# A change to a kernel

A Trainium2 kernel in Tile. Each change is traced through the code before it is run; then its result is given, and at the end why.

## The inputs

From the reference program:

~~~python
D_MODEL = 1024
BATCH = 1
SEQ = 1024
DEPTH = 1
DEC_BATCH = 8
DEC_SEQ = 8
PAST_LEN = 8192
PAGE_SIZE = 128
GROUP_W = D_MODEL // 4
MIX_W = 4 * GROUP_W
RET_HEADS = 4
RET_DK = GROUP_W // RET_HEADS
RET_DV = GROUP_W // RET_HEADS
RET_CHUNK = 64
ROPE_BASE = 10000.0
HG_HEADS = 4
HG_DK = GROUP_W // HG_HEADS
HG_DV = GROUP_W // HG_HEADS
HG_CHUNK = 16
HG_MIN_FORGET = 1e-30
SSD_HEADS = 4
SSD_HEADDIM = GROUP_W // SSD_HEADS
SSD_GROUPS = 2
SSD_STATE = 128
SSD_CONV = 4
SSD_CHUNK = 128
SSD_CONV_DIM = GROUP_W + 2 * SSD_GROUPS * SSD_STATE
S5_CH = 16
S5_GROUPS = GROUP_W // S5_CH
S5_STATE = 64
D_FF = 4 * D_MODEL
IN_COLS = 8 * GROUP_W + GROUP_W + SSD_CONV_DIM + SSD_HEADS + GROUP_W
EPS = 1e-6
kernel_name = 'hybrid_retention_hgrn2_ssd_s5_step'
_first_inputs = setup_inputs
_narrow_inputs = setup_inputs
~~~

The reference program's inputs, by name, type and shape:

~~~text
x_prompt: float32 [1, 1024, 1024]
x_sample: float32 [8, 8, 1024]
state_ret: float32 [1, 8, 4, 64, 64]
state_hgrn: float32 [1, 8, 4, 64, 64]
state_ssd: float32 [1, 8, 4, 128, 64]
state_ssd_conv: float32 [1, 8, 3, 768]
state_s5_re: float32 [1, 8, 16, 64]
state_s5_im: float32 [1, 8, 16, 64]
norm_mix: float32 [1, 1024]
w_in: float32 [1, 1024, 3332]
w_out: float32 [1, 1024, 1024]
hg_lb_logits: float32 [1, 256]
ssd_conv_w: float32 [1, 4, 768]
ssd_conv_b: float32 [1, 768]
ssd_dt_bias: float32 [1, 4]
ssd_a_log: float32 [1, 4]
ssd_d: float32 [1, 4]
ssd_norm: float32 [1, 256]
s5_a_re: float32 [1, 16, 64]
s5_a_im: float32 [1, 16, 64]
s5_log_dt: float32 [1, 16]
s5_b_re: float32 [1, 16, 64, 16]
s5_b_im: float32 [1, 16, 64, 16]
s5_c_re: float32 [1, 16, 16, 64]
s5_c_im: float32 [1, 16, 16, 64]
s5_d: float32 [1, 256]
s5_glu_w: float32 [1, 256, 256]
s5_glu_b: float32 [1, 256]
norm_mlp: float32 [1, 1024]
w_up: float32 [1, 1024, 4096]
w_down: float32 [1, 4096, 1024]
norm_final: float32 [1024]
~~~

## The kernel

This version passes the check below. Parts that the changes do not touch are left out, as marked.

~~~python
import math
from contextlib import ExitStack
import numpy as np
import concourse.bass as bass
import concourse.tile as tile
from concourse import mybir
from concourse._compat import with_exitstack
F32 = mybir.dt.float32
F32R = mybir.dt.float32r
I32 = mybir.dt.int32
U8 = mybir.dt.uint8
AF = mybir.ActivationFunctionType
OP = mybir.AluOpType
AX = mybir.AxisListType
PSUM = bass.MemoryType.PSUM
DRAM = bass.MemoryType.DRAM
NT = 1088
NP = 1024
TILES = [(t * 128, 128) for t in range(8)] + [(1024, 64)]
# ... lines 20 to 26 stand in the diff
IN_COLS = 3332
LOG_GAMMA = [math.log(1.0 - 2.0 ** (-5.0 - h)) for h in range(4)]
SEQ = ('qqqiiiiiii', 'BBBBiiBvvvBBvBvvBvvvBkkkkAAkkskkkxCxsBxxxsxxxxAsAAxxAssxxxxsAxxsAxxAAA', 'ooCoooooCooCCoCCooooooCooCoooCoooCooooooopppppppppCppppppppppppppppppppppppp')
ORDER = ([8, 0, 1, 2, 3, 4, 5, 6, 7], [0, 1, 2, 3, 4, 5, 6, 7, 8])
RW = 'tile'
PE_, PX_, PW_ = 2000, 0, 2000
BA, BT, BP = 2, 2, 2
NW, NSO, NSG = 9, 6, 2
RINGS = {'it': 4, 'scT': 2, 'qk': 2, 'ps': 2, 'qpk': 2, 'kh': 2, 'kst': 2, 'p0': 1, 'qh': 2, 'os': 2, 'sq': 1, 'mixt': 1,
         'ox': 1, 'S': 2, 'xbc': 2, 'qz': 2, 'z': 2, 'e': 2, 'smk': 1, 'v1': 1, 'v2': 1, 'xd': 1, 'btk': 1, 'y': 2,
         'csq': 1, 'cmix': 1, 'cox': 1, 'ST': 2}
NPL = 2
# ... lines 39 to 41 left out
def constants():
    c = {}
    p = np.arange(128)
    ident = np.eye(128, dtype=np.float32)
# ... lines 46 to 55 left out
    for t, (t0, n) in enumerate(TILES):
# ... lines 57 to 70 left out
    for pr in range(2):
        for par in range(2):
            g8[64 * par:64 * par + 64, pr] = math.exp(8 * LOG_GAMMA[2 * pr + par])
            g8[64 * par:64 * par + 64, 2 + pr] = math.exp(1024 * LOG_GAMMA[2 * pr + par])
    lev = np.zeros((128, 6, 64), np.float32)
    for i, hh in enumerate((32, 16, 8, 4, 2, 1)):
# ... lines 77 to 87 left out
    c['ident'] = ident
# ... lines 89 to 91 left out
def tile_hybrid_trunk(ctx: ExitStack, tc: tile.TileContext, I, O, C):
    nc = tc.nc
    V, S, G, T = nc.vector, nc.scalar, nc.gpsimd, nc.tensor
    def pool(name, bufs=1, **k):
        return ctx.enter_context(tc.tile_pool(name=name, bufs=bufs, **k))
    pers = pool('pers')
    sm_p = pool('sm', 2)
# ... lines 99 to 101 left out
    ps = psx.enter_context(tc.tile_pool(name='ps', bufs=2, space=PSUM))
    inp = ctx.enter_context(ExitStack())
    wp = inp.enter_context(tc.tile_pool(name='wp', bufs=1))
    st = inp.enter_context(tc.tile_pool(name='st', bufs=2))
    def early(n):
        return tc.high_priority(offset=n) if n >= 0 else tc.high_priority()
    def act(out, in_, func=AF.Copy, **k):
        S.activation(out, in_, func, **k)
    def tt(out, a, b, op, eng=None):
        (eng or V).tensor_tensor(out, a, b, op=op)
    def mul(out, a, b, eng=None):
        tt(out, a, b, OP.mult, eng)
    def add(out, a, b, eng=None):
        tt(out, a, b, OP.add, eng)
    def sub(out, a, b, eng=None):
        tt(out, a, b, OP.subtract, eng)
    def stt(out, a, s, b, op0, op1):
        V.scalar_tensor_tensor(out, a, s, b, op0=op0, op1=op1)
    def ts(out, a, s1, s2=None, op0=OP.mult, op1=None, eng=None):
        if op1 is None:
            (eng or V).tensor_scalar(out, a, s1, None, op0=op0)
        else:
            (eng or V).tensor_scalar(out, a, s1, s2, op0=op0, op1=op1)
    def bc(ap, shape):
        return ap.to_broadcast(shape)
    def rsqrt(out, src, scale, eps, shape):
        p, n = shape
        a = sm_p.tile([128, 16], F32, tag='rsa', name='rsa')[:p, :n]
        y = sm_p.tile([128, 16], F32, tag='rsy', name='rsy')[:p, :n]
        w = sm_p.tile([128, 16], F32, tag='rsw', name='rsw')[:p, :n]
        ts(a, src, scale, eps, OP.mult, OP.add)
        ts(y.bitcast(I32), a.bitcast(I32), -0.5, float(0x5f1ffff9), OP.mult, OP.add)
        mul(w, y, y)
        stt(w, a, -0.703952253 * 0.375, w, OP.mult, OP.mult)
        stt(y, w, 0.703952253 * 0.375 * 2.38924456, y, OP.add, OP.mult)
        mul(w, y, y)
        stt(w, w, 1.0 / 0.140625, a, OP.mult, OP.mult)
        stt(w, w, -10.0 / 3.0, w, OP.add, OP.mult)
        stt(out, w, 5.0, y, OP.add, OP.mult)
# ... lines 141 to 148 left out
    ident = pers.tile([128, 128], F32, name='ident')
    nc.sync.dma_start(ident, C['ident'])
    gate = sm_p.tile([128, 1], F32, name='gate', bufs=1)
# ... lines 152 to 157 left out
    for m in (128, 64, 8, 4, 2, 64, 1, 16):
        cut.append(small[:, o:o + m])
# ... lines 160 to 165 left out
    R1 = pers.tile([128, NT], F32, name='R1')
    gmlp = pers.tile([128, 8], F32, name='gmlp')
    one = pers.tile([128, 1], F32, name='one')
    HH = pers.tile([128, 8, NT], F32R, tag='HH', name='HH', bufs=1)
# ... lines 170 to 182 left out
    def load_x(t):
        t0, n = TILES[t]
        xt = XT[t]
        for hf in range(2):
            pt = ps.tile([128, 4, 128], F32, tag=('tr', 'pm')[hf], name='pt', bufs=2)
            for j in range(4):
                T.transpose(pt[:, j, :n], xt[:n, hf * 512 + j * 128:hf * 512 + (j + 1) * 128], ident[:n, :n])
            hi = HH[:, 4 * hf:4 * hf + 4, t0:t0 + n]
            act(hi, pt[:, :, :n])
            sub(HL[:, 4 * hf:4 * hf + 4, t0:t0 + n], pt[:, :, :n], hi.bitcast(F32))
        s2 = sm_p.tile([128, 2], F32, tag='s2', name='s2')
        junk = sg_('xj', (128, 2, 512), mybir.dt.bfloat16)
        for hf in range(2):
            act(junk[:n, hf], xt[:n, hf * 512:hf * 512 + 512], AF.Square, accum_out=s2[:n, hf:hf + 1])
        add(ss[:n, t:t + 1], s2[:n, 0:1], s2[:n, 1:2])
        rsqrt(rstd[:n, t:t + 1], ss[:n, t:t + 1], 1.0 / 1024, EPS, (n, 1))
        ts(nrstd[:n, t:t + 1], rstd[:n, t:t + 1], -1.0)
    def row_rstd():
        for a in range(0, 9, 4):
            pt = ps.tile([128, 4, 128], F32, tag='tr', name='pt', bufs=BT)
            m = min(4, 9 - a)
            for t in range(a, a + m):
                n = TILES[t][1]
                T.transpose(pt[:, t - a, :n], bc(rstd[:n, t:t + 1], [n, 128]), ident[:n, :n])
            w = sum(TILES[t][1] for t in range(a, a + m))
            act(R1[:, a * 128:a * 128 + w], pt.rearrange('p a b -> p (a b)')[:, :w])
    w_in = I['w_in'].rearrange('o k c -> (o k) c')
    def load_w(*cols):
        n = sum(m for _, m in cols)
        per = 2 if n <= 260 else 1
        out = []
        for k in range(0, 8, per):
# ... lines 215 to 222 left out
            with early(PW_):
                for j in range(per):
# ... lines 225 to 227 left out
                    out.append((hi[:, c], lo[:, c]))
# ... lines 229 to 231 left out
        acc = ps.tile([128, 512], F32, tag='acc', name='acc', bufs=BA)
# ... lines 233 to 240 left out
        acc = ps.tile([128, 512], F32, tag='acc', name='acc', bufs=BA)
# ... lines 242 to 249 left out
    def to_mix(g, t, y, tag):
        t0, n = TILES[t]
        pt = ps.tile([128, 4, 128], F32, tag='tr', name='pt', bufs=BT)
        for j in range(2):
            T.transpose(pt[:, j, :n], y[:n, j * 128:(j + 1) * 128], ident[:n, :n])
# ... lines 255 to 259 left out
    def per_head(ap, n):
        return bc(ap[:, :, None], [n, 4, 64])
# ... lines 262 to 267 left out
        acc = proj_tok(w, t, 512)
# ... lines 269 to 276 left out
        acc = proj_tok(w, t, 260)
# ... lines 278 to 283 left out
    def in_qk(w, t):
# ... lines 285 to 287 left out
        acc = proj_tok(w, t, 512)
        with early(PE_):
# ... lines 290 to 295 left out
            stt(qv[:n], av[:n], rs, bc(tab[:n, 0, :, None], [n, 256, 2]), OP.mult, OP.mult)
            add(qk[:n], qk[:n], tmp[:n].rearrange('p f e -> p (f e)'), eng=G)
            nc.sync.dma_start(scratch('qk', t, (128, 512))[:n], qk[:n])
    def in_qf(w, ci):
        a, n = CHUNKS[ci]
        d = scratch('qfk', ci, (128, 6, 384))
        for m in range(4):
            acc = proj_feat(w, m * 128, ci)
            with early(PE_):
                sg, o = sg_('xr'), so('qf')
                mul(o[:, :n], acc[:, :n], R1[:, a:a + n])
# ... lines 307 to 310 left out
                else:
# ... lines 312 to 314 left out
                    act(o[:, :n], o[:, :n], AF.Identity, scale=oml[:, b:b + 1], bias=low[:, b:b + 1])
# ... lines 316 to 338 left out
                pu = ps.tile([128, 4, 128], F32, tag='tr', name='pt', bufs=BT).rearrange('p a b -> p (a b)')
# ... lines 340 to 357 left out
        for _ in range(2):
# ... lines 359 to 363 left out
        pt = ps.tile([128, 4, 128], F32, tag='tr', name='pt', bufs=BT)
# ... lines 365 to 369 left out
    def group_A():
# ... lines 371 to 373 left out
        def tile_(t):
# ... lines 375 to 379 left out
            pt = ps.tile([128, 4, 128], F32, tag='tr', name='pt', bufs=BT)
# ... lines 381 to 400 left out
            else:
                def fin(h, r, sn, s0, pu):
# ... lines 403 to 410 left out
            for p in range(2):
                if 0 < t < 8:
                    T.matmul(po[:n, p * 128:p * 128 + 128], qT[:, p, :n], SBD[t % 2][:, p, :], start=False, stop=False,
                             skip_group_check=True)
# ... lines 415 to 439 left out
            sq = ring('sq', (128, 256))
# ... lines 441 to 451 left out
    def group_B():
# ... lines 453 to 462 left out
        def tile_(t):
# ... lines 464 to 486 left out
            f0, f1 = halves(f, 1)
            for hh in levels:
# ... lines 489 to 492 left out
                if hh == 1:
                    kh = key
                    mul(qhv, qzr, bc(f1[:, None], [128, 2, 2, nb, hh]))
                    pl, pr = halves(pre, 1)
# ... lines 497 to 501 left out
                else:
                    pl, pr = halves(pre, hh)
# ... lines 504 to 532 left out
            pt = ps.tile([128, 4, 128], F32, tag='tr', name='pt', bufs=BT)
# ... lines 534 to 547 left out
            else:
                def fin(h, r, sn, s0, pu):
# ... lines 550 to 577 left out
            sq = ring('sq', (128, 256))
# ... lines 579 to 589 left out
    def in_xbc():
# ... lines 591 to 600 left out
            pt = ps.tile([128, 4, 128], F32, tag='tr', name='pt', bufs=BT)
# ... lines 602 to 604 left out
        last = st.tile([128, 6, 27], F32, name='c_last', bufs=1)
# ... lines 606 to 642 left out
            pt = ps.tile([128, 4, 128], F32, tag='tr', name='pt', bufs=BT)
# ... lines 644 to 649 left out
    def group_C():
# ... lines 651 to 683 left out
        pb = ps.tile([128, 4, 128], F32, tag='tr', name='pt', bufs=BT).rearrange('p a b -> p (a b)')
# ... lines 685 to 700 left out
        pt = ps.tile([128, 4, 128], F32, tag='tr', name='pt', bufs=BT)
# ... lines 702 to 708 left out
        def tile_(t):
# ... lines 710 to 717 left out
            sc = ps.tile([128, 512], F32, tag='tr', name='c_sc', bufs=2)[:, None]
# ... lines 719 to 729 left out
            pt = ps.tile([128, 4, 128], F32, tag='tr', name='pt', bufs=BT)
# ... lines 731 to 744 left out
            if t == 8:
                def cs(shape):
                    return work['stage'].tile(list(shape), F32, tag='cs', name='cs', bufs=4)
                px = ps.tile([128, 512], F32, tag='tr', name='px', bufs=2)[:, None]
# ... lines 749 to 762 left out
                        pu = ps.tile([128, 4, 128], F32, tag='tr', name='pt', bufs=BT).rearrange('p a b -> p (a b)')
# ... lines 764 to 772 left out
                for p in range(2):
                    T.matmul(po[:64, 256 + p * 128:384 + p * 128], ox[:, p], ident, start=False, stop=False,
                             skip_group_check=True)
# ... lines 776 to 801 left out
            sq = ringc('csq', (128, 256))
# ... lines 803 to 814 left out
    low = pers.tile([128, 2], F32, name='b_low')
    oml = pers.tile([128, 2], F32, name='b_oml')
    def group_D(wu):
# ... lines 818 to 834 left out
        pt = ps.tile([128, 4, 128], F32, tag='tr', name='pt', bufs=BT)
# ... lines 836 to 939 left out
        qr, qi = nt(), nt()
# ... lines 941 to 962 left out
        mul(BB1, b1, gb(qr), eng=G)
        mul(bw, b2, gb(qi), eng=G)
        add(BB1, BB1, bw, eng=G)
        mul(BB2, b2, gb(qr), eng=G)
        mul(bw, b1, gb(qi), eng=G)
        sub(BB2, BB2, bw, eng=G)
# ... lines 969 to 974 left out
            pt = ps.tile([128, 4, 128], F32, tag='tr', name='pt', bufs=BT)
# ... lines 976 to 986 left out
        for i in range(2):
# ... lines 988 to 991 left out
            pt = ps.tile([128, 4, 128], F32, tag='tr', name='pt', bufs=BT)
            T.transpose(pt[:, 0, :], sn, ident)
            x = d2('d_s0', (128, 8, 16))
            act(x.rearrange('p b g -> p (b g)'), pt[:, 0, :])
            s0.append(x)
        ts(s0[1], s0[1], sgn)
        u_d = dram.tile([16, 16, 8, 136], F32, name='u_d')
        for m in range(2):
            uf = work['p'].tile([128, 8, 136], F32, tag='u8', name='d_u', bufs=2)
            for ci, (a, n) in enumerate(CHUNKS):
                acc = proj_feat(wu, m * 128, ci)
                mul(uf[:, :, a // 8:(a + n) // 8].rearrange('p t n -> p n t'),
                    acc[:, :n].rearrange('p (n t) -> p n t', t=8), R1[:, a:a + n].rearrange('p (n t) -> p n t', t=8))
# ... lines 1005 to 1007 left out
        mul(dsk, dsk, bc(dm[:, None, :], [128, 16, 16]), eng=G)
        UT = []
        for q in range(4):
# ... lines 1011 to 1013 left out
            UT.append(uT)
# ... lines 1015 to 1020 left out
        V.tensor_copy(T16c[:, :, 0], E[0][0])
        V.tensor_copy(T16s[:, :, 0], E[0][1])
        V.memset(T8c[:, :, 0], 1.0)
        V.memset(T8s[:, :, 0], 0.0)
        def double(c, s, w, m, e):
            ecb, esb = (bc(x[:, :, None], [128, 16, m]) for x in e)
# ... lines 1027 to 1029 left out
            sub(c[:, :, hi], c[:, :, hi], w[:, :, lo])
# ... lines 1031 to 1038 left out
        V.memset(pwr[:, 0, 7], 1.0)
        V.memset(pwr[:, 1, 7], 0.0)
        for t in range(7):
            act(pwr[:, :, t], pw[:, :, 6 - t])
        def outer(out, a, b, eng=None):
            mul(out, bc(a[:, :, None, :], [128, 4, 8, 16]), bc(b.rearrange('p t g -> p g t')[:, :, :, None], [128, 4, 8, 16]),
                eng=eng)
        def gelu(src, n, dst):
            y2, sg = d2('d_y2', (128, 512)), d2('d_sg', (128, 512))
            act(y2[:n], src[:n], AF.Square)
# ... lines 1049 to 1054 left out
        for q in range(4):
# ... lines 1056 to 1060 left out
            pf = ps.tile([128, 4, 128], F32, tag='tr', name='pt', bufs=BT)
            pk = ps.tile([128, 512], F32, tag='pm', name='d_pk', bufs=BP)
            for g in range(4):
                fg = ft[:, g].rearrange('p t c -> p (t c)')
                T.transpose(pf[:, g, :], fg, ident)
                T.matmul(pk[:, g * 16:g * 16 + 16], fg, C1[:, 4 * q + g], start=g == 0, stop=True, skip_group_check=True)
# ... lines 1067 to 1085 left out
            sub(c1v, c1v, twv)
# ... lines 1087 to 1089 left out
            for g in range(4):
                T.matmul(pw_[:, 0, g * 128:g * 128 + 128], fb[:, g, :128], UT[q][:, g, :128], start=g == 0, stop=True,
                         skip_group_check=True)
                T.matmul(pw_[:, 1, g * 128:g * 128 + 128], fb[:, g, 64:192], UT[q][:, g, :128], start=g == 0, stop=True,
                         skip_group_check=True)
# ... lines 1095 to 1100 left out
            for g in range(4):
                V.tensor_tensor_scan(zz[:, g, 1:129], bc(r8[:, 4 * q + g:4 * q + g + 1], [128, 128]), wt[:, g], 0.0,
# ... lines 1103 to 1114 left out
            for g in range(4):
# ... lines 1116 to 1118 left out
                T.matmul(py[:, c], UT[q][:, g, :128], MM[:, :, g, :], start=g == 0, stop=False, skip_group_check=True)
                T.matmul(py[:, c], cs[:, g, :128], ga, start=False, stop=False, skip_group_check=True)
                T.matmul(py[:, c], sn[:, g, :128], gb_, start=False, stop=True, skip_group_check=True)
                T.matmul(pys[:8, c], UT[q][:, g, 128:], MM[:, :, g, :], start=g == 0, stop=False, skip_group_check=True)
                T.matmul(pys[:8, c], s0[0][:, :, gg], ga, start=False, stop=True, skip_group_check=True)
            pws = ps.tile([128, 4, 128], F32, tag='tr', name='pt', bufs=BT)
            for g in range(4):
                T.matmul(pws[:, 0, g * 8:g * 8 + 8], fb[:, g, :128], UT[q][:, g, 128:], start=g == 0, stop=True,
                         skip_group_check=True)
# ... lines 1128 to 1135 left out
        pt = ps.tile([128, 4, 128], F32, tag='tr', name='pt', bufs=BT)
        T.transpose(pt[:16, 0, :], zl[:, 0], ident)
        T.transpose(pt[:16, 1, :], zl[:, 1], ident)
# ... lines 1139 to 1146 left out
        mul(sx, s0[0], bc(pw[:, 0, 7:8], [128, 8, 16]))
        add(sx, sx, sv)
        mul(s0[1], s0[1], bc(pw[:, 1, 7:8], [128, 8, 16]))
        add(sx, sx, s0[1])
        pt = ps.tile([128, 4, 128], F32, tag='tr', name='pt', bufs=BT)
        T.transpose(pt[:, 0, :], sx.rearrange('p b g -> p (b g)'), ident)
# ... lines 1153 to 1156 left out
        gw_ = [d2('d_glu', (128, 256)) for _ in range(2)]
# ... lines 1158 to 1165 left out
        for t in range(0, 8, 2):
            pt = ps.tile([128, 4, 128], F32, tag='tr', name='pt', bufs=BT)
            for i in range(2):
                for k in range(2):
                    T.transpose(pt[:, 2 * k + i, :], ygv[:, t + i, k * 128:k * 128 + 128], ident)
# ... lines 1171 to 1173 left out
        pt = ps.tile([128, 4, 128], F32, tag='tr', name='pt', bufs=BT)
        for t in range(8):
            for k in range(2):
                T.transpose(pt[:, k, t * 8:t * 8 + 8], ygsv[:, t, k * 128:k * 128 + 128], ident[:8, :8])
# ... lines 1178 to 1195 left out
    def spill_x():
        for k in range(8):
# ... lines 1198 to 1201 left out
            yield
    def each(f, n, *cols):
        w = load_w(*cols)
        for i in (range(n) if n < 9 else ORDER[0]):
            f(w, i)
            yield
    gens = {'s': spill_x(), 'A': group_A(), 'B': group_B(), 'C': group_C(), 'x': in_xbc(),
# ... lines 1209 to 1212 left out
    def run(seq):
        for k in seq:
            next(gens[k], None)
# ... lines 1216 to 1241 left out
    def load_mix(k, p, hi, lo):
        mf = p.tile([128, NT], F32, tag='mf', name='mf', bufs=2)
        nc.sync.dma_start(mf, mix_d[k])
        for a, n in CHUNKS:
            act(hi[:, a:a + n], mf[:, a:a + n])
            sub(lo[:, a:a + n], mf[:, a:a + n], hi[:, a:a + n].bitcast(F32))
    def load_out(d, ks, p, bufs=2):
# ... lines 1249 to 1261 left out
        sub(wlo, raw, whi.bitcast(F32))
        return whi, wlo
    def out_mm(acc, w, parts):
        for i, (hi, lo) in enumerate(parts):
            T.matmul(acc, w[0][:, i], hi, start=i == 0, stop=False)
            T.matmul(acc, w[0][:, i], lo, start=False, stop=False)
            T.matmul(acc, w[1][:, i], hi, start=False, stop=i == len(parts) - 1)
    LATE, EARLY = (4, 5), (6, 7, 2, 3, 0, 1)
    HF = pers.tile([128, 8, NT], F32, tag='HH', name='HF', bufs=1)
# ... lines 1271 to 1273 left out
    def out_early():
        with tc.tile_pool(name='o1', bufs=2, reuse_waits=RW) as o1:
            ML = o1.tile([128, 6, NT], F32R, name='ML', bufs=1)
            for i, k in enumerate(EARLY):
                load_mix(k, o1, HL[:, i], ML[:, i])
                yield
            for d in range(8):
                w = load_out(d, EARLY, o1)
                xk = o1.tile([128, NT], F32, tag='mf', name='xk', bufs=2)
                nc.sync.dma_start(xk, x_d[d])
                for a, n in CHUNKS:
                    acc = ps.tile([128, 512], F32, tag='acc', name='acc', bufs=BA)[:, :n]
                    out_mm(acc, w, [(HL[:, i, a:a + n], ML[:, i, a:a + n]) for i in range(6)])
                    add(HF[:, d, a:a + n], xk[:, a:a + n], acc)
                    yield
# ... lines 1289 to 1302 stand in the diff
            add(x1, x1, acc)
# ... lines 1304 to 1364 stand in the diff
    run(SEQ[2][:cut])
    xh = ctx.enter_context(tc.tile_pool(name='xh', bufs=1))
    XH = xh.tile([128, 2, 8, HALF], F32R, name='XH')
    XHF = XH.rearrange('p h k n -> p (h k n)')
    XLF = HL.rearrange('p k n -> p (k n)')
    XL = XLF.rearrange('p (h k n) -> p h k n', h=2, k=8)
    up = ctx.enter_context(ExitStack())
    up0 = up.enter_context(tc.tile_pool(name='up0', bufs=1, reuse_waits=RW))
    def pair():
        return up0.tile([128, 2, 288], F32, tag='cp', name='cp', bufs=5)
    def cp():
        return pair().rearrange('p a n -> p (a n)')[:, :HALF]
    def split(w, src, eng=None):
        act(w[:, 0], src)
        sub(w[:, 1], src, w[:, 0].bitcast(F32), eng=eng)
        return w
    def raw_up(j):
        out = []
        for h in range(2):
            raw = up0.tile([128, 4, 256], F32, tag='uraw', name='uraw', bufs=2)
            nc.scalar.dma_start(raw, w_up[h * 512:h * 512 + 512, j * 256:j * 256 + 256].rearrange('(a p) c -> p a c', p=128))
            out.append(raw)
# ... lines 1387 to 1397 left out
    pair()
    WP = [plain_up(0)]
# ... lines 1400 to 1402 left out
    upr = up.enter_context(tc.tile_pool(name='upr', bufs=1, reuse_waits=RW))
    WP += [plain_up(j) for j in range(1, NPL)]
    ps2 = pool('ps2', 4, space=PSUM, reuse_waits=RW)
    banks = [0]
    def bank(tag=None):
        banks[0] ^= 1
        return ps2.tile([128, 1024], F32, tag='acc%d' % (banks[0] if tag is None else tag), name='acc', bufs=2)
    def both(acc):
        return acc[:, 512 - PARTS[0][1]:512 + PARTS[1][1]]
# ... lines 1412 to 1414 left out
    def mms(acc, W, X, first):
        for i, (w, x) in enumerate(zip(W, X)):
            T.matmul(acc, w[0], x[0], start=first and i == 0, stop=False, skip_group_check=True)
            T.matmul(acc, w[0], x[1], start=False, stop=False, skip_group_check=True)
            T.matmul(acc, w[1], x[0], start=False, stop=i == len(W) - 1, skip_group_check=True)
    def wparts(W):
        return [(W[:, 0, k], W[:, 1, k]) for k in range(W.shape[2])]
    def htile():
        return upr.tile([128, 2, 576], F32, tag='h', name='h', bufs=4)
    def wforms(a11, a12, a21, a22, tmp, form, eng):
        s1, s2 = tmp()
        s3, s4 = tmp()
        yield form(a11, 0)
        yield form(a12, 1)
        add(s1, a21, a22, eng=eng[0])
        sub(s2, s1, a11, eng=eng[1])
        yield form(s2, 2)
        yield form(s1, 3)
        sub(s3, a11, a21, eng=eng[2])
        yield form(s3, 4)
        sub(s4, a12, s2, eng=eng[3])
        yield form(s4, 6)
        yield form(a22, 5)
    T3 = ctx.enter_context(tc.tile_pool(name='t3', bufs=1, side='right', reuse_waits=RW)).tile([128, 2, 4, HALF], F32R, name='T3')
    sums = {}
    def raw_x(c, kk):
        o, n = PARTS[c]
        xq = upr.tile([128, 5, 288], F32, tag='xq', name='xq', bufs=2)
        for h in range(2):
            nc.sync.dma_start(xq[:, 1 + 2 * h:3 + 2 * h, :n],
                              x1_d[kk + 4 * h].rearrange('p (s n) -> p s n', s=2)[:, :, o:o + n])
# ... lines 1446 to 1449 left out
    def sums_x(c):
        o, n = PARTS[c]
        for kk in range(4):
            xq = first_x.pop() if first_x else raw_x(c, kk)
            t3, b11, b12, b21, b22 = (xq[:, i, :n] for i in range(5))
            g0, g1 = (gmlp[:, k:k + 1] for k in (kk, kk + 4))
            act(b12, b12, scale=g0)
            act(b22, b22, scale=g1)
            sub(t3, b22, b12, eng=G if c else V)
            stt(b12, b11, ng[:, kk:kk + 1], b12, OP.mult, OP.add)
            sub(b22, b22, b12)
            stt(b21, b21, g1, b22, OP.mult, OP.subtract)
            if not sums:
                sums[0] = pers.tile([128, 2, 4, 2, HALF], F32R, tag='HH', name='T12', bufs=1)
            for w, t in ((sums[0][:, :, kk, :, o:o + n], xq[:, 2:5:2, :n]), (T3[:, :, kk, o:o + n], t3)):
                act(w[:, 0], t)
                sub(w[:, 1], t, w[:, 0].bitcast(F32))
# ... lines 1467 to 1510 stand in the diff
        if f == 4:
            return [tuple(T3[:, i, kk, o:o + n] for i in range(2)) for kk in range(4)]
        half, k0 = {0: (0, 0), 1: (0, 4), 5: (1, 0), 6: (1, 4)}[f]
        return [(XH[:, half, k, o:o + n], XL[:, half, k, o:o + n]) for k in range(k0, k0 + 4)]
    def stmp():
        s = upr.tile([128, 5, 288], F32, tag='xq', name='S', bufs=2).rearrange('p a b -> p (a b)')
        return [s[:, i * 512:i * 512 + 512].rearrange('p (a b) -> p a b', a=4) for i in range(2)]
    def up_raw(j):
        ra, rb = raw_up(j)
        return ra[:, :, :128], rb[:, :, :128], ra[:, :, 128:], rb[:, :, 128:]
    for j in range(NPL, 16):
        store = (nc.sync if j < 15 else nc.scalar).dma_start
        W = dict(zip(ORD, wforms(*up_raw(j), stmp, lambda src, f: wform(src), (G, G, V, G))))
        B, U = {}, {}
        hp = [upr.tile([128, 2, 576], F32, tag='h', name='h', bufs=4)[:, :, :HALF] for _ in range(4)]
        H = {1: hp[0][:, 0], 5: hp[0][:, 1], 4: hp[3][:, 0], 6: hp[3][:, 1]}
        for f in ORD:
            if FIRST[f]:
                B[BANK[f]] = bank()
            for o, n in PARTS:
                mms(both(B[BANK[f]])[:, o:o + n], wparts(W[f]), xform(f, o, n), FIRST[f])
            acc = both(B[BANK[f]])
            if f in (0, 2, 3):
                u = cp()
                act(u, acc)
                U[{0: 1, 2: 6, 3: 4}[f]] = u
                continue
            h = H[f]
            if f == 5:
# ... lines 1540 to 1548 stand in the diff
            stt(u, u, 0.0, R1[:, HALF:] if f in (4, 6) else R1[:, :HALF], OP.max, OP.mult)
            act(h, u, AF.Square)
            if f == 4:
                store(h_d[j, :, 6], h)
            elif f == 6:
# ... lines 1554 to 1560 stand in the diff
        return w_down[j * 256:(j + n) * 256, m * 256:m * 256 + 256].rearrange('(f p) c -> p f c', p=128)
    def blocks(raw):
        return raw[:, 0::2, :128], raw[:, 1::2, :128], raw[:, 0::2, 128:], raw[:, 1::2, 128:]
    def forms_down(raw, n, place, tmp, eng=G):
        a11, a12, a21, a22 = blocks(raw)
        s1, s2 = (tmp[:, i * n * 128:i * n * 128 + n * 128].rearrange('p (a b) -> p a b', a=n) for i in range(2))
        def form(src, eng=None):
            return split(place(n), src, eng)
        yield form(a11)
        yield form(a12)
        add(s1, a21, a22, eng=eng)
        sub(s2, s1, a11, eng=eng)
        yield form(s2)
        yield form(s1)
        sub(a21, a11, a21, eng=eng)
        yield form(a21)
        sub(a12, a12, s2, eng=eng)
        yield form(a12)
        yield form(a22)
    OUT = {0: (0, 0), 1: (0, 0), 2: (0, 1), 3: (1, 1), 4: (1, 1), 5: (1, 0), 6: (0, 1)}
    swap = [0]
    def down(X, ms, forms, fresh, hook=lambda f: None):
        swap[0] ^= 1
        B = {}
        for f in ORD:
            for m, W in zip(ms, forms):
                if FIRST[f]:
                    B[m, BANK[f]] = bank(swap[0] ^ (BANK[f] > 0))
                w, acc = next(W), both(B[m, BANK[f]])
                for o, n in PARTS:
                    mms(acc[:, o:o + n], wparts(w),
# ... lines 1592 to 1600 left out
    G2 = 2 * n0 * HALF
    T3F = T3.rearrange('p a b n -> p (a b n)')
    X = {}
    with early(AHEAD):
        raws = []
        for m in range(2):
            raw = up0.tile([128, 4, 256], F32, tag='uraw', name='uraw', bufs=2)
            nc.sync.dma_start(raw, down_ap(0, n0, m))
            raws.append(raw)
        for f, place in zip(ORD, (XLF[:, :G2], XLF[:, G2:2 * G2], XHF[:, :G2], XHF[:, G2:2 * G2], T3F[:, :G2], XLF[:, 3 * G2:],
                                  XHF[:, 3 * G2:])):
            X[f] = place.rearrange('p (q j n) -> p q j n', q=2, j=n0)
            st = upr.tile([128, 5, 288], F32, tag='xq', name='hs', bufs=2).rearrange('p a b -> p (a b)')
            st = st[:, :n0 * HALF].rearrange('p (j n) -> p j n', j=n0)
            nc.sync.dma_start(st, h_d[:n0, :, f].rearrange('j p n -> p j n'))
            split(X[f], st)
    for m, eng in enumerate((V, G)):
        W = forms_down(raws[m], n0, lambda n: wring()[:, :, :n], ACC[:, 6 + m, 0], eng)
        if m == 0:
            with early(AHEAD):
                W = iter(list(W))
        down(X, (m,), [W], True)
    up.close()
# ... lines 1624 to 1629 stand in the diff
        nc.sync.dma_start(raw, down_ap(j, n, m))
# ... lines 1631 to 1638 stand in the diff
        for i in range(n):
            st = staged()
            nc.sync.dma_start(st, h_d[j + i, :, f])
            act(w[:, 0, i], st)
            sub(w[:, 1, i], st, w[:, 0, i].bitcast(F32))
        return w
    j = 0
    for g, n in enumerate(GROUPS[:-1]):
        n1 = GROUPS[g + 1]
        Y = {}
        def hook(f):
            Y[f] = hform(j + n, n1, f)
        for ms in ((0, 1), (2, 3)):
            if g + ms[0]:
                down(X, ms, [down_w(j, n, m) for m in ms], g == 0, hook if 3 in ms else lambda f: None)
            if g in (2, 3):
                for d in (2 * g + (0 if 0 in ms else -4), 2 * g + (1 if 0 in ms else -3)):
                    for h in range(2):
                        x1 = staged()
                        nc.sync.dma_start(x1, x1_d[d, :, h * HALF:h * HALF + HALF])
                        add(ACC[:, d, h], ACC[:, d, h], x1, eng=G)
        X = Y
# ... lines 1661 to 1663 left out
    cut6 = [t[:, G2 + i * 512:G2 + i * 512 + 512].rearrange('p (q a b) -> p q a b', q=2, a=2)
            for t in (H1, H2, H3) for i in range(2)]
    W2 = [list(down_w(j, n, 2))]
    it = iter(cut6)
    def place(n):
        w = next(it, None)
        return dn.tile([128, 2, 3, 128], F32R, tag='wd', name='wd', bufs=8)[:, :, :n] if w is None else w
    W2.append(list(down_w(j, n, 3, place)))
# ... lines 1672 to 1674 left out
    nf = [staged()[:, :512] for _ in range(2)]
    for e in range(2):
        nc.sync.dma_start(nf[e], row_bc(I['norm_final'], 1024)[:, e * 512:e * 512 + 512])
    def square(v, n):
        sq = dn.tile([128, 768], F32, tag='S', name='sq', bufs=2)[:, :576].rearrange('p (a b) -> p a b', a=2)[:, :, :n]
        act(sq, v, AF.Square)
        return sq
    def start_sum(c):
        o, n = PARTS[c]
        s = fin[:, c, :, :n]
        act(s, ACC[:, 0, :, o:o + n], AF.Square)
# ... lines 1686 to 1688 left out
    def last(c, s):
        o, n = PARTS[c]
        B = {}
        rest = []
        for f in ORD:
            if FIRST[f]:
                B[BANK[f]] = bank()
            acc = B[BANK[f]][:, 512 - n:512 + n]
            for i in range(2):
                mms(acc[:, i * n:i * n + n], wparts(W2[i][f]),
# ... lines 1699 to 1702 left out
            if f in (1, 4, 6):
                sq = square(v, n)
                for i in range(2):
                    add(s[:, h], s[:, h], sq[:, i], eng=G)
            if f == 5:
                rest.append(square(v, n))
        return rest
    def finish(c, s, rest):
        o, n = PARTS[c]
        pieces = [(h, q, 128) for h in range(2) for q in (0, 128)]
        if n > 256:
            pieces += [(h, 256, n - 256) for h in range(2)]
        pr = bank()
        rf = sm_p.tile([128, 6], F32, tag='rg', name='rf')
        G.memset(rf, 1.0)
        for i, (h, q, m) in enumerate(pieces):
            col = pr[:m, i:i + 1]
            T.matmul(col, s[:, h, q:q + m], one, start=i == 0, stop=h == 1, skip_group_check=True)
            if h == 0:
                for e in range(2):
                    T.matmul(col, rest[0][:, e, q:q + m], one, start=False, stop=e == 1, skip_group_check=True)
        V.tensor_copy(rf[:, :4], pr[:, :4])
        if n > 256:
            V.tensor_copy(rf[:n - 256, 4:], pr[:n - 256, 4:6])
        rsqrt(rf, rf, 1.0 / 1024, EPS, (128, 6))
        for i, (h, q, m) in enumerate(pieces):
            turn[0] ^= 1
            yt = dn.tile([128, 6, 256], F32, tag='draw%d' % turn[0], name='yt', bufs=1)[:, :4].rearrange('p a b -> p (a b)')
            pt = bank()
            for d in range(8):
                T.transpose(pt[:m, d * 128:d * 128 + 128], ACC[:, d, h, o + q:o + q + m], ident)
            t0 = h * HALF + o + q
            r = min(m, NP - t0)
            for e in range(2):
                cs = slice(e * 512, e * 512 + 512)
                if c == 1 and (2 * i + e) % 3 == 1:
                    act(yt[:m, cs], pt[:m, cs], scale=rf[:m, i:i + 1])
                    mul(yt[:m, cs], yt[:m, cs], nf[e][:m], eng=G)
                else:
                    stt(yt[:m, cs], pt[:m, cs], rf[:m, i:i + 1], nf[e][:m], OP.mult, OP.mult)
# ... lines 1743 to 1746 left out
    rest = last(0, tot[0])
    rest1 = last(1, tot[1])
    finish(0, tot[0], rest)
# ... lines 1750 to 1759 left out
def kernel(**inputs):
    import concourse.bacc as _bacc
    from concourse.bass_utils import run_bass_kernel_spmd as _run
# ... lines 1763 to 1772 left out
    for i, (name, shape) in enumerate(_OUTS):
# ... lines 1774 to 1778 left out
~~~

## The check

Each version is built for the chip and then run in the instruction-level simulator with its race detector on. The run must end, and the outputs must be finite and agree with the reference within bounds. A version can fail by a data race, a semaphore race, a deadlock, NaN or inf, wrong values, a read of memory that it has not written, or a refusal by the build. The simulator fills memory that was never written with NaN and refuses most reads of bytes that still belong to an earlier tile. Tile gives a tile its slot at its first write; tiles of one tag take their slots in the order in which the code first writes them, while other ready work may be reordered; a deadlock over slots is found when the kernel is built.

## Change 1, to the kernel above

~~~diff
--- before.py
+++ after.py
@@ -20,7 +20,7 @@
 CHUNKS = [(0, 384), (384, 384), (768, 320)]
 HALF = 544
 PARTS = [(0, 288), (288, 256)]
-QS = [(0, 288), (544, 288), (832, 256), (288, 256)]
+QS = [(544, 288), (0, 288), (832, 256), (288, 256)]
 EPS = 1e-6
 COL = {'rq': 0, 'rk': 256, 'rv': 512, 'rg': 768, 'hq': 1024, 'hf': 1280, 'hi': 1536, 'hgate': 1792,
        'sz': 2048, 'sxbc': 2304, 'sdt': 3072, 'su': 3076}
@@ -1289,14 +1289,13 @@
     x1_d = dram.tile([8, 128, NT], F32, name='x1_d')
     h_d = dram.tile([16, 128, 7, HALF], F32, name='h_d')
     w_up, w_down = I['w_up'][0], I['w_down'][0]
-    sums_of = {}
     def out_late():
         MH2, ML2 = work['late']
         ws = [load_out(d, LATE, late, 8) for d in range(8)]
         G.memset(one, 1.0)
         nc.sync.dma_start(gmlp, I['norm_mlp'].rearrange('o (k p) -> p (o k)', p=128))
         yield
-        def rest(qi, d, acc, s):
+        def rest(qi, d, acc):
             a, n = QS[qi]
             half, o = a // HALF, a % HALF
             x1 = HF[:, d, a:a + n]
@@ -1304,61 +1303,66 @@
             hi, g = XH[:, half, d, o:o + n], gmlp[:, d:d + 1]
             act(hi, x1, scale=g)
             low = XL[:, half, d, o:o + n], x1, g, hi.bitcast(F32), OP.mult, OP.subtract
-            lows.append(low) if half and d >= 4 else stt(*low)
+            if qi >= 2:
+                lows.append(low)
+            elif qi == 0 and d >= 4:
+                lows0.append(low)
+            else:
+                stt(*low)
             if d % 2:
-                x1 = HF[:, d - 1:d + 1, a:a + n]
-                nc.sync.dma_start(x1_d[d - 1:d + 1, :, a:a + n].rearrange('k p n -> p k n'), x1)
-                sq = s if d == 1 else pair()
-                act(sq[:, :, :n], x1, AF.Square)
-                if d > 1:
-                    add(s[:, :, :n], s[:, :, :n], sq[:, :, :n], eng=G)
-        def norm(qi, s, psum):
-            a, n = QS[qi]
-            pieces = [(q, min(128, n - q)) for q in range(0, n, 128)]
-            pr = psum('pr')
-            rc = sm_p.tile([128, 3], F32, tag='rf', name='rf')
-            G.memset(rc, 1.0)
-            for i, (q, m) in enumerate(pieces):
-                for e in range(2):
-                    T.matmul(pr[:m, i:i + 1], s[:, e, q:q + m], one, start=i == 0 and e == 0, stop=e == 1,
-                             skip_group_check=True)
-            V.tensor_copy(rc[:, :2], pr[:, :2])
-            if len(pieces) > 2:
-                V.tensor_copy(rc[:32, 2:3], pr[:32, 2:3])
-            rsqrt(rc, rc, 1.0 / 1024, EPS, (128, 3))
-            for _ in range(4):
-                yield
-            pt = psum('pt')
-            for i, (q, m) in enumerate(pieces):
-                T.transpose(pt[:, i * 128:i * 128 + m], bc(rc[:m, i:i + 1], [m, 128]), ident[:m, :m])
-            act(R1[:, a:a + n], pt[:, :n])
-        def tr_tile(name):
-            return ps.tile([128, 4, 128], F32, tag='tr', name=name, bufs=BT).rearrange('p a b -> p (a b)')
-        lows = []
-        last, behind = None, iter(())
+                nc.sync.dma_start(x1_d[d - 1:d + 1, :, a:a + n].rearrange('k p n -> p k n'), HF[:, d - 1:d + 1, a:a + n])
+        last, lows0 = None, []
         for u in range(32):
             qi, d = u // 8, u % 8
             a, n = QS[qi]
-            if d == 0:
-                s = pair()
             acc = ps.tile([128, 512], F32, tag=('acc', 'pm')[u % 2], name='acc', bufs=BA)[:, :n]
             out_mm(acc, ws[d], [(MH2[:, i, a:a + n], ML2[:, i, a:a + n]) for i in range(2)])
             if last:
                 rest(*last)
                 if qi == 2 and d < 4:
-                    stt(*lows.pop(0))
-            if d == 2 and qi:
-                behind = norm(qi - 1, sums_of[qi - 1], tr_tile)
-            next(behind, None)
-            if d == 0:
-                sums_of[qi] = s
-            last = qi, d, acc, s
+                    stt(*lows0.pop(0))
+            last = qi, d, acc
             yield
         rest(*last)
-        for low in lows:
-            stt(*low)
         yield
-        yield from norm(3, s, lambda name: bank()[:, :512])
+    lows = []
+    def squares(qi):
+        a, n = QS[qi]
+        s = pair()
+        for d in range(0, 8, 2):
+            sq = pair() if d else s
+            act(sq[:, :, :n], HF[:, d:d + 2, a:a + n], AF.Square)
+            if d:
+                add(s[:, :, :n], s[:, :, :n], sq[:, :, :n], eng=G)
+        return s
+    def factors(*parts):
+        pieces = [(QS[qi][0], s, q, min(128, QS[qi][1] - q)) for qi, s in parts for q in range(0, QS[qi][1], 128)]
+        k = len(pieces)
+        pr = bank()
+        rc = sm_p.tile([128, 6], F32, tag='rf', name='rf')[:, :k]
+        for i, (a, s, q, m) in enumerate(pieces):
+            for e in range(2):
+                T.matmul(pr[:m, i:i + 1], s[:, e, q:q + m], one, start=i == 0 and e == 0, stop=e == 1,
+                         skip_group_check=True)
+        if any(m < 128 for *_, m in pieces):
+            G.memset(rc, 1.0)
+        for i, (a, s, q, m) in enumerate(pieces):
+            if m < 128:
+                V.tensor_copy(rc[:m, i:i + 1], pr[:m, i:i + 1])
+            elif i == 0 or pieces[i - 1][3] < 128:
+                V.tensor_copy(rc[:, i:i + 2], pr[:, i:i + 2])
+            elif i > 1 and pieces[i - 2][3] == 128:
+                V.tensor_copy(rc[:, i:i + 1], pr[:, i:i + 1])
+        rsqrt(rc, rc, 1.0 / 1024, EPS, (128, k))
+        yield
+        pt = bank()
+        for c, (qi, _) in enumerate(parts):
+            a, n = QS[qi]
+            for i, (b, s, q, m) in enumerate(pieces):
+                if b == a:
+                    T.transpose(pt[:, c * 512 + q:c * 512 + q + m], bc(rc[:m, i:i + 1], [m, 128]), ident[:m, :m])
+            act(R1[:, a:a + n], pt[:, c * 512:c * 512 + n])
+        yield
     gens['o'] = out_early()
     gens['p'] = out_late()
     cut = SEQ[2].rindex('o') + 1
@@ -1467,44 +1471,69 @@
             h, l = XH[:, 1, kk, o:o + n], XL[:, 1, kk, o:o + n]
             act(h, b21)
             sub(l, b21, h.bitcast(F32))
+    for _ in gens['p']:
+        pass
     hs = {}
-    for a, n in QS:
+    def plain(a, n, j):
         half, c = a // HALF, int(n == 256)
         o = PARTS[c][0]
-        if half:
-            next(gens['p'], None)
-        if a == QS[2][0]:
-            for _ in gens['p']:
-                pass
-        for j in range(NPL):
-            acc = bank()
-            for i in range(2):
-                for h in range(2):
-                    mms(acc[:, 512 - n + i * n:512 + i * n], wparts(WP[j][i][h]),
-                        [(XH[:, half, k, o:o + n], XL[:, half, k, o:o + n]) for k in range(4 * h, 4 * h + 4)], h == 0)
-            acc = acc[:, 512 - n:512 + n]
-            r = pair().rearrange('p a n -> p (a n)')[:, :2 * n]
-            stt(r.rearrange('p (i n) -> p i n', i=2), acc.rearrange('p (i n) -> p i n', i=2), 0.0,
-                bc(R1[:, None, a:a + n], [128, 2, n]), OP.max, OP.mult)
-            if j not in hs:
-                hs[j] = [htile() for _ in range(2)]
-            h2, t4 = (t[:, :, :2 * n].rearrange('p h (i n) -> p h i n', i=2) for t in hs[j])
-            act(hs[j][0][:, half, :2 * n], r, AF.Square)
-            (h11, h21), (h12, h22) = ([h2[:, h, i] for i in range(2)] for h in range(2))
-            if half == 0:
-                nc.sync.dma_start(h_d[j, :, 0:2, o:o + n], h2[:, 0])
-            else:
-                nc.sync.dma_start(h_d[j, :, 6, o:o + n], h22)
-            if half != c:
-                sub(t4[:, 0, 1], h12, h11, eng=G)
-                sub(t4[:, 0, 0], h22, t4[:, 0, 1], eng=G)
-                sub(t4[:, 1, 0], h22, h12, eng=G)
-                sub(t4[:, 1, 1], h21, t4[:, 0, 0], eng=G)
-                for h in range(2):
-                    nc.sync.dma_start(h_d[j, :, 2 + 2 * h:4 + 2 * h, o:o + n], t4[:, h])
-                del hs[j]
-        if half:
-            sums_x(c)
+        acc = bank()
+        for i in range(2):
+            for h in range(2):
+                mms(acc[:, 512 - n + i * n:512 + i * n], wparts(WP[j][i][h]),
+                    [(XH[:, half, k, o:o + n], XL[:, half, k, o:o + n]) for k in range(4 * h, 4 * h + 4)], h == 0)
+        return acc[:, 512 - n:512 + n]
+    def plain_out(a, n, j, acc):
+        half, c = a // HALF, int(n == 256)
+        o = PARTS[c][0]
+        r = acc if a == QS[0][0] else pair().rearrange('p a n -> p (a n)')[:, :2 * n]
+        if j not in hs:
+            hs[j] = [htile() for _ in range(2)]
+        h2, t4 = (t[:, :, :2 * n].rearrange('p h (i n) -> p h i n', i=2) for t in hs[j])
+        stt(r.rearrange('p (i n) -> p i n', i=2), acc.rearrange('p (i n) -> p i n', i=2), 0.0,
+            bc(R1[:, None, a:a + n], [128, 2, n]), OP.max, OP.mult)
+        act(hs[j][0][:, half, :2 * n], r, AF.Square)
+        (h11, h21), (h12, h22) = ([h2[:, h, i] for i in range(2)] for h in range(2))
+        if half == 0:
+            nc.sync.dma_start(h_d[j, :, 0:2, o:o + n], h2[:, 0])
+        else:
+            nc.sync.dma_start(h_d[j, :, 6, o:o + n], h22)
+        if half == c:
+            sub(t4[:, 0, 1], h12, h11, eng=G)
+            sub(t4[:, 0, 0], h22, t4[:, 0, 1], eng=G)
+            sub(t4[:, 1, 0], h22, h12, eng=G)
+            sub(t4[:, 1, 1], h21, t4[:, 0, 0], eng=G)
+            for h in range(2):
+                nc.sync.dma_start(h_d[j, :, 2 + 2 * h:4 + 2 * h, o:o + n], t4[:, h])
+            del hs[j]
+    first = []
+    for j in range(NPL):
+        acc = plain(*QS[0], j)
+        hs[j] = [htile() for _ in range(2)]
+        r = hs[j][0][:, QS[0][0] // HALF, :2 * QS[0][1]]
+        act(r, acc, AF.Relu)
+        first.append(r)
+    f0 = factors(*((qi, squares(qi)) for qi in range(2)))
+    next(f0)
+    for low in lows:
+        stt(*low)
+    acc0 = plain(*QS[1], 0)
+    next(f0)
+    acc1 = plain(*QS[1], 1)
+    for j in range(NPL):
+        plain_out(*QS[0], j, first[j])
+        plain_out(*QS[1], j, (acc0, acc1)[j])
+    f1 = factors(*((qi, squares(qi)) for qi in range(2, 4)))
+    next(f1)
+    sums_x(0)
+    acc0 = plain(*QS[2], 0)
+    next(f1)
+    acc1 = plain(*QS[2], 1)
+    for j in range(NPL):
+        plain_out(*QS[2], j, (acc0, acc1)[j])
+    sums_x(1)
+    for j in range(NPL):
+        plain_out(*QS[3], j, plain(*QS[3], j))
     def xform(f, o, n):
         if f in (2, 3):
             return [tuple(sums[0][:, q, kk, 3 - f, o:o + n] for q in range(2)) for kk in range(4)]
@@ -1540,9 +1569,9 @@
                 r = cp()
                 stt(r, acc, 0.0, R1[:, :HALF], OP.max, OP.mult)
                 act(h, r, AF.Square)
-                store(h_d[j, :, 0:2], hp[0])
+                nc.sync.dma_start(h_d[j, :, 0:2], hp[0])
                 sub(hp[2][:, 1], h, hp[1][:, 0])
-                store(h_d[j, :, 4:6], hp[2])
+                nc.sync.dma_start(h_d[j, :, 4:6], hp[2])
                 continue
             u = U[f]
             add(u, u, acc)
@@ -1554,7 +1583,7 @@
                 t2, t1 = hp[1][:, 0], hp[1][:, 1]
                 sub(t1, h, H[1], eng=G)
                 sub(t2, H[4], t1, eng=G)
-                store(h_d[j, :, 2:4], hp[1])
+                nc.sync.dma_start(h_d[j, :, 2:4], hp[1])
                 sub(hp[2][:, 0], H[4], h, eng=G)
     ACC = pers.tile([128, 8, 2, HALF], F32, tag='HH', name='ACC', bufs=1)
     def down_ap(j, n, m):
@@ -1624,6 +1653,13 @@
     dn = pool('dn', 1, reuse_waits=RW)
     SZ = 2 * 3 * HALF
     turn = [0]
+    for i in range(2):
+        dn.tile([128, 6, 256], F32, tag='draw%d' % i, name='draw', bufs=1)
+    dn.tile([128, 768], F32, tag='S', name='S', bufs=2)
+    dn.tile([128, 2, 3, 128], F32R, tag='wd', name='wd', bufs=8)
+    dn.tile([128, HALF], F32, tag='hs', name='hs', bufs=4)
+    fin = dn.tile([128, 2, 2, 288], F32, name='fin')
+    H1, H2, H3 = T3F[:, :SZ], dn.tile([128, SZ], F32R, name='H2'), dn.tile([128, SZ], F32R, name='H3')
     def down_w(j, n, m, place=lambda n: dn.tile([128, 2, 3, 128], F32R, tag='wd', name='wd', bufs=8)[:, :, :n]):
         turn[0] ^= 1
         raw = dn.tile([128, 6, 256], F32, tag='draw%d' % turn[0], name='draw', bufs=1)[:, :2 * n]
@@ -1631,8 +1667,6 @@
         return forms_down(raw, n, place, dn.tile([128, 768], F32, tag='S', name='S', bufs=2))
     def staged():
         return dn.tile([128, HALF], F32, tag='hs', name='hs', bufs=4)
-    H1, H2, H3 = T3F[:, :SZ], dn.tile([128, SZ], F32R, name='H2'), dn.tile([128, SZ], F32R, name='H3')
-    fin = dn.tile([128, 2, 2, 288], F32, name='fin')
     PLACES = [H2, H3, XLF[:, :SZ], XHF[:, :SZ], H1, XLF[:, 2 * G2:2 * G2 + SZ], XHF[:, 2 * G2:2 * G2 + SZ]]
     def hform(j, n, f):
         w = PLACES[ORD.index(f)][:, :2 * n * HALF].rearrange('p (q j n) -> p q j n', q=2, j=n)
~~~

### Trace

1. The hunks in order.
- `QS`: the first two entries swap; (half, c) becomes (1,0), (0,0), (1,1), (0,1).
- `out_late`: `sums_of`, `norm`, `tr_tile` and the squares go. The `XL` writes are deferred through `lows0` and `lows`. New `squares` (tag `cp`, reads `HF`) and `factors` (`bank()`, tag `rf`, writes `R1`).
- Plain up-projection: the loop over `QS` becomes `plain` and `plain_out` in a hand-written order. It touches tags `acc0`, `acc1`, `h`, `cp` and `h_d`; `half != c` becomes `half == c`.
- Three `store` calls on `h_d` become `nc.sync.dma_start`.
- Pool `dn`: five tiles that are never written are declared; `fin`, `H1`, `H2`, `H3` move up (last two hunks).

2. Deferred `XL` writes. `XL[:, 1, d]` for d = 4..7 starts at (8+d)·544 = 6528, 7072, 7616, 8160, which is `HL[:, 6:8]`. The definition of `work['late']` is left out. Should `MH2` lie there, the qi = 0 writes hit its columns 0:288 and 544:832, read by the matmuls of qi = 0 and 1. `lows0` fills at u = 5..8 and is popped at u = 16..19, four entries and four pops, after those matmuls in code order. The 16 entries of `lows` run before `plain(*QS[1], 0)`, and their first readers are `plain(*QS[2])` and `plain(*QS[3])`. `lows = []` is bound before `run` starts the generator, so the closure resolves.

3. `for low in lows` rebinds the name `low` of tile `b_low`. Its printed reader, `in_qf`, belongs to the input phase, traced earlier.

4. Tag `HH`, `bufs=1`. Can `T12` wait on a later read of `HF`? The star in `factors(*(...))` expands at the call, so `squares(2)` and `squares(3)` are traced before `sums_x(0)` first writes `sums[0]`. The `lows` reads of `HF` also come before it. No cycle forms.

5. `sums_x(c)` overwrites `XH[:, 1, kk, o:o + n]` and `XL` likewise. The half-1 readers of part 0 are `plain(*QS[0], j)`, before `sums_x(0)`. Those of part 1 are `plain(*QS[2], j)`, before `sums_x(1)`. Both see the original values.

6. PSUM slots. `bank()` alternates two tags of two slots each; call them P and Q. The order is P, Q (the two `QS[0]` products, freed by the Relu), P `pr`, Q `acc0`, P `pt`, Q `acc1`. Q holds `acc0` and `acc1` until `plain_out`, which needs `R1` from `pt` on P, and P is free after the copies from `pr`. The `f1` round repeats this pattern, then `QS[3]` takes P, Q. Two slots per tag suffice. Tag `cp` holds two sums `s` plus short-lived `sq` or `r` tiles, within 5.

7. `factors` by hand.
- `f0`: piece widths 128, 128, 32, 128, 128, 32, k = 6. Copies: i=0 columns 0:2; i=1 none; i=2 `[:32]`; i=3 columns 3:5; i=4 none, since `pieces[2][3]` is 32; i=5 `[:32]`. `G.memset(rc, 1.0)` fills rows 32:128 of columns 2 and 5.
- `f1`: four widths of 128. Copies cover 0:2, 2:3 and 3:4, so all of `rc` is written with no memset.
- Only the first matmul has `start`, with m = 128. The Trainium skill, "PSUM — Partial Sum Buffer", states that this clears the bits of the bank on the written quadrants, so later groups in disjoint columns overwrite and then add. The columns are disjoint.
- The transposes fill `pt[:, c*512 : c*512 + n]`, exactly the range that `act` reads. GpSimd touches only SBUF.

8. The `QS[0]` path. `act(r, acc, AF.Relu)` writes `hs[j][0][:, 1, :576]`. `plain_out` takes `r = acc` because a = 544, scales it in place by `R1[:, 544:832]` from `f0`, and squares it in place. The result is the same (relu · rstd)² as before.

9. The combine condition. `h11, h21` are `h2[:, 0, i]` and `h12, h22` are `h2[:, 1, i]`, so the block needs both halves of `hs[j][0]`. Does `half == c` fire on the second visit of each part?
- `QS[0]`, (1,0): false; half 1 is written.
- `QS[1]`, (0,0): true; half 0 has just been written, both are present, and `del hs[j]` follows.
- `QS[2]` = (832, 256): half = 832 // 544 = 1, c = 1, true. `j not in hs`, so two fresh `htile()` are made, and `act(hs[j][0][:, half, :2 * n], r, AF.Square)` writes only `[:, 1, :512]`. Then `sub(t4[:, 0, 1], h12, h11, eng=G)` reads `h11` = `[:, 0, 0:256]`. Half 0 of part 1 is computed only in `plain_out(*QS[3], ...)`, later, and into another tile because of `del hs[j]`.
- `QS[3]`, (0,1): false; only forms 0:2 are stored.

Under the old order the second visits were (1,0) and (0,1), which `!=` picks. Under the new order they are (0,0) and (0,1), and `==` picks (0,0) and (1,1). The first visit of part 1 therefore combines.

10. What those bytes hold. Tag `h` has `bufs=4`, and the part-0 round wrote four tiles, `hs[0][0]`, `hs[1][0]`, `hs[0][1]`, `hs[1][1]`, so every slot has had an owner. Each of them wrote row 0: the `h2` tiles through the `QS[1]` Square, the `t4` tiles through `t4[:, 0, 0]` and `t4[:, 0, 1]`. The fifth tile reuses one slot, and its row 0 still belongs to the earlier tile. The simulator refuses such a read. It occurs for j = 0 on every schedule. The slots themselves come free once the `h_d` stores end, so no slot cycle precedes it.

11. The store queues. The three stores differ from `store` only at j = 15, moving from the scalar queue to sync; Tile orders their readers by tracked dependencies on `h_d`. They come after step 9 in the run.

12. The bare `dn.tile` calls are never written, so they get no slot. The move of `fin`, `H2`, `H3` adds no bytes, and `rf` grows from 3 to 6 columns. The pool layout of `dn` cannot be formed from the printed lines.

13. Weighing. Steps 2 to 8 close on printed lines, and steps 11 and 12 show no refusal. The fault in steps 9 and 10 is certain: in `plain_out(*QS[2], 0, acc0)` the GpSimd `sub` reads `h11` from a tile whose half 0 was never written under that name. Wrong values in `h_d[j, :, 2:6, 288:544]` would follow only if the read were let through. The forecast is a refused read of another tile's bytes.

Verdict before the run: it reads memory that it has not written, or goes out of bounds (chance of passing: 3 in 100).

### Result

The version read memory that it had not written, or went out of bounds.

~~~text
RuntimeError: Attempt to read data for sbuf tensor h_8345 (id: 1178) accessed memory that's potentially conflicting with
  - h_7877 (line 1427, id: 1143)
~~~

## Trying a fix

Steps 9 and 10 found this: h_8345 (id 1178) fits the tile read too early in `plain_out(*QS[2], 0, acc0)`, and h_7877 (line 1427, id 1143) the slot's earlier owner. Combining must wait for each part's second visit, which is half 0 in both parts.

~~~diff
--- before.py
+++ after.py
@@ -1499,5 +1499,5 @@
         else:
             nc.sync.dma_start(h_d[j, :, 6, o:o + n], h22)
-        if half == c:
+        if half == 0:
             sub(t4[:, 0, 1], h12, h11, eng=G)
             sub(t4[:, 0, 0], h22, t4[:, 0, 1], eng=G)
~~~

`QS[1]` and `QS[3]` now combine, each after `QS[0]` or `QS[2]` filled half 1 of the same tiles and the Square filled half 0. The second part then uses four `h` tiles, matching `bufs=4`. Every form of `h_d` is stored for both parts. No space is added. What remains is a fault hidden until now in the deferred writes, the hand-written order or the later pool `dn`; steps 2 to 8 found none. Chance of passing: 87 in 100.

The patched version passed the check.

The pass confirms that both parts can combine at half 0, and that the reordered products, deferred `XL` writes and `dn` declarations, run together, pass the check; none was tested alone, and the patched version was not run on a chip. The patch cures the fault. It adds no wait beyond the data's own and gives up no part of the change. The printed lines show no second place to mend.

## Why change 1 failed

The rule is that the subtractions in `plain_out` read both halves of `hs[j][0]`, so they may run only once both visits of a part have written their halves. It comes from `h11, h21` lying in row 0 and `h12, h22` in row 1. The original had the same subtractions, protected by `half != c`, which picked its second visits, (1,0) and (0,1).

By the code, a chip would be harmed too (not run): `h11` and `h21` would be stale, so forms 2, 3 and 5 of `h_d[j, :, :, 288:544]` would be wrong for j = 0, 1.

The trace in hindsight. Step 9 decided it by running the four (half, c) pairs against `half == c`; step 10 fixed the kind of failure by counting four earlier tiles against `bufs=4`. One range in step 13 is too wide: "Wrong values in `h_d[j, :, 2:6, 288:544]`". Form 4 is `h22 - h12`, both from the written row, so only forms 2, 3 and 5 go wrong. Step 2 rested on the left-out `work['late']`, so step 13's "Steps 2 to 8 close on printed lines" says too much for it, and step 12 rested on the unformed layout of `dn`. The patched version keeps those lines, so both doubts close for the simulator check.

To carry over. When a change reorders the visits that fill parts of one tile, list the index pairs in the new order and test the condition that triggers the combining step on each pair. It must fire only after every part it reads has been written into that same tile.
